# A change to a kernel

A Trainium2 kernel in raw Bass. Each change is traced through the code before it is run; then its result is given, and at the end why.

## The inputs

From the reference program:

~~~python
D_MODEL = 1024
BATCH = 1
SEQ = 256
DEPTH = 2
HEAD_DIM = 64
ATTN_SCALE = HEAD_DIM ** -0.5
SWA_HEADS = D_MODEL // 128
SWA_KV_HEADS = SWA_HEADS // 4
SWA_GROUP = SWA_HEADS // SWA_KV_HEADS
SWA_WINDOW = 128
SWA_BLOCK = 128
SC_WIDTH = D_MODEL // 2
SC_KSIZE = 3
MOBA_HEADS = D_MODEL // 128
MOBA_BLOCK = 256
MOBA_TOPK = 3
MOBA_QCHUNK = 32
N_ALIBI_HEADS = SWA_HEADS + MOBA_HEADS
FFN_HIDDEN = -(-8 * D_MODEL // (3 * 256)) * 256
ALPHA = (2 * DEPTH) ** 0.25
BETA = (8 * DEPTH) ** -0.25
LN_EPS = 1e-5
A_Q = SWA_HEADS * HEAD_DIM
A_KV = SWA_KV_HEADS * HEAD_DIM
C_QKV = MOBA_HEADS * HEAD_DIM
PROJ_SIZES = (A_Q, A_KV, A_KV,
              SC_WIDTH, SC_WIDTH, SC_WIDTH,
              C_QKV, C_QKV, C_QKV,
              D_MODEL, D_MODEL, D_MODEL)
PROJ_SPLITS = tuple(int(s) for s in np.cumsum(PROJ_SIZES)[:-1])
PROJ_WIDTH = int(sum(PROJ_SIZES))
CTX_LEN = 256
GRID_W = 64
EPS = 1e-6
HALF = 0.5
D_FF = 2816
N_ADA = 9
CONV_CH = 384
CONV_K = 31
N_HEADS = 8
def setup_inputs(seed=0):
    out = dict(first_inputs(seed))
    for name, value in second_inputs(seed + 1).items():
        if name != "x":
            out[name + "_2"] = value
    return out
def setup_inputs(seed=0):
    import zlib
    import numpy as np
    out = dict(_drawn_inputs(seed))
    spreads = {}
    factors = {'attn_sinks': 8.0,
     'ctx_2': 4.66,
     'g_ffn1_2': 8.0,
     'g_mix_2': 8.0,
     'b_dw_2': 32.433,
     'ln_g_conv_2': 46.503,
     'ln_b_conv_2': 51.507,
     'b_pw_conv_2': 32.049,
     'g_qnorm_2': 8.0,
     'w_uq_2': 2.749,
     'g_kvnorm_2': 8.0,
     'b_fourier_2': 31.445,
     'b_bgate_2': 24.105,
     'g_ffn2_2': 8.0,
     'g_final_2': 7.764}
    for name, (base, spread) in spreads.items():
        noise = np.random.default_rng([zlib.crc32(name.encode()), seed]).standard_normal(out[name].shape)
        drawn = base * np.exp(spread * noise) if base else spread * noise
        out[name] = jnp.asarray(drawn.astype(out[name].dtype))
    for name, factor in factors.items():
        out[name] = (out[name] * factor).astype(out[name].dtype)
    return out
~~~

## The kernel

This version passes the check below. Parts that the changes do not touch are left out, as marked.

~~~python
from contextlib import ExitStack
import numpy as np
import concourse.bass as bass
from concourse import mybir
ALU = mybir.AluOpType
ACT = mybir.ActivationFunctionType
F32 = mybir.dt.float32
F32R = mybir.dt.float32r
AX_X = mybir.AxisListType.X
P = 128
L = 2
D = 1024
DT = D // P
S = 256
QT = S // P
HD = 64
H = 8
FF = 2816
# ... lines 19 to 24 stand in the diff
SLOTS = 4
SLOT = 8 * P
NADA = 9
CT = 3
TAPS = 31
PAD = TAPS // 2
ROPE = 32
QK = HD + ROPE
QLT, KVT = 3, 2
FG = 4
SLOPES = [2.0 ** (-8.0 * (i + 1.0) / (2 * H)) for i in range(2 * H)]
# ... lines 36 to 85 left out
class Tally:
    def __init__(self, eng, sem):
        self.eng, self.sem, self.n, self.per, self.it = eng, sem, 0, 0, 0
    def add(self, ins, k=1):
        ins.then_inc(self.sem, k)
        self.n += k
        return ins
    def wait(self, k=0):
        self.n += k
        self.eng.wait_ge(self.sem, self.n + self.per * self.it)
# ... lines 96 to 129 left out
def program(nc, xT, ctxT, w_stream, w_ada, c_d, par1_d, par2_d, cst0_d, cst1_d, cst2_d, dft_d, out):
    plan = Plan()
    U = plan.start
    T2 = 2 * S
    with ExitStack() as ctx:
        def sem(name):
            return ctx.enter_context(nc.semaphore(name))
        def sb(where, name, shape, dt=F32):
            return where.enter_context(nc.sbuf_tensor(name, shape, dt))
        raw = sb(ctx, "raw", [P, SLOTS, SLOT])
        whi = sb(ctx, "whi", [P, SLOTS, SLOT], F32R)
        wlo = sb(ctx, "wlo", [P, SLOTS, SLOT], F32R)
        cst0 = sb(ctx, "cst0", [P, NCST0])
        cst2 = sb(ctx, "cst2", [P, NCST2])
        par2 = sb(ctx, "par2", [P, NPAR2])
        mod = sb(ctx, "mod", [P, L, NADA * DT, 2])
        h = sb(ctx, "h", [P, DT, T2])
        cs = sb(ctx, "cs", [P, 2, D])
# ... lines 148 to 153 stand in the diff
        gates = sb(one, "gates", [P, 24, S])
        qa = sb(one, "qa", [P, 4, S])
        ka = sb(one, "ka", [P, S])
        va = sb(one, "va", [P, QT, P])
        qc = sb(one, "qc", [P, 4, S])
        kc = sb(one, "kc", [P, 4, S])
        vc = sb(one, "vc", [P, QT, 4 * P])
        bbb = sb(one, "bbb", [P, 12, S])
        x1 = sb(one, "x1", [P, DT, S])
        x1hi = sb(one, "x1hi", [P, DT, S], F32R)
        x1lo = sb(one, "x1lo", [P, DT, S], F32R)
        y1hi = sb(one, "y1hi", [P, 12, S], F32R)
        y1lo = sb(one, "y1lo", [P, 12, S], F32R)
        lg = sb(one, "lg", [P, 2 * H, S])
        pt1 = sb(one, "pt1", [P, 2, QT * S])
# ... lines 169 to 174 stand in the diff
        yhi = sb(two, "yhi", [P, 9, T2], F32R)
        ylo = sb(two, "ylo", [P, 9, T2], F32R)
        big1 = sb(two, "big1", [P, DT, T2])
        big2 = sb(two, "big2", [P, DT, T2])
        vt = sb(two, "vt", [P, 4, T2])
        vpad = sb(two, "vpad", [P, CT, 2, S + 2 * PAD])
        acc = sb(two, "acc", [P, CT, T2])
        pp = sb(two, "pp", [P, 4, T2])
# ... lines 183 to 185 left out
        def over(name, before, shape, dt):
# ... lines 187 to 200 left out
        banks = [ctx.enter_context(nc.psum_tensor(f"bank{b}", [P, 512], F32)) for b in range(SLOTS)]
        aux = ctx.enter_context(nc.psum_tensor("aux", [P, 4, 512], F32))
        banks += [aux[:, b, :] for b in range(4)]
        def p1(name, l, n):
            at, _ = PAR1[name]
            return par1[:, at + l * n:at + (l + 1) * n]
# ... lines 207 to 211 left out
        dist = {k: cst1[:, CST1[f"dist_{k}"][0]:CST1[f"dist_{k}"][0] + QT * S] for k in "ac"}
# ... lines 213 to 216 left out
        s_used = sem("unit_used")
# ... lines 218 to 222 left out
        s_const = sem("constants_landed")
        s_c = sem("c_landed")
# ... lines 225 to 227 left out
        s_val = sem("dve_value_ready")
        s_dop = sem("dve_operand_ready")
        s_split = sem("act_split_ready")
        s_sread = sem("scores_read")
        s_prob = sem("probs_ready")
        s_outv = sem("out_ready")
        s_aval = sem("act_value_ready")
        s_mid = sem("first_block_out")
        s_ahi = sem("act_high_ready")
# ... lines 237 to 242 left out
        s_score = sem("scores_ready")
        s_turned = sem("probs_turned")
# ... lines 245 to 260 left out
        def after(u):
            return s_free[u % SLOTS], plan.freed(u) + 1
# ... lines 263 to 266 left out
        def _(sp):
            used = Tally(sp, s_used)
            def load(u, it=0, per=0):
                if u >= SLOTS:
                    sp.wait_ge(s_low, u - SLOTS + 1 + per * it)
# ... lines 272 to 276 left out
                sp.dma_start(raw[:, u % SLOTS, 0:n], src.rearrange("(p n) -> p n", p=P)).then_inc(s_land[u % SLOTS], 16)
            def run(u0, n, per):
                iters = n // per
                if iters > 1:
                    with sp.Fori(0, iters - 1) as i:
                        for j in range(per):
                            load(u0 + j, i, per)
                for u in range(u0 + max(iters - 1, 0) * per, u0 + n):
                    load(u)
# ... lines 286 to 301 stand in the diff
            for m in range(DT):
                sp.wait_ge(s_outv, m + 1)
                sp.dma_start(out[:, m * S:(m + 1) * S], big1[:, m, S:T2]).then_inc(s_out, 16)
            sp.wait_ge(s_out, 16 * DT)
        @block.gpsimd
# ... lines 307 to 312 stand in the diff
                    stage, j = free[name]
                    pool.wait_ge(*after(U[stage] + j))
                if name == "fup100":
                    pool.wait_ge(s_mid, DT)
                def load(r, i):
                    n = P * D
                    at = (first + r) * n
                    src = w_ada[at:at + n] if i is None else w_ada[bass.ds(per * n * i + at, n)]
# ... lines 321 to 332 left out
        def _(act):
            val, stat, turned, head = (Tally(act, s) for s in (s_val, s_stat, s_turned, s_head))
            sc = nc.scalar
            def high(u, it=0, per=0):
                if u >= plan.units:
                    return
                act.wait_ge(s_land[u % SLOTS], 16 * (u // SLOTS + 1) + 16 * (per // SLOTS) * it)
                if u >= SLOTS:
                    act.wait_ge(s_used, u - SLOTS + 1 + per * it)
                n = plan.kt[u] * P
                sc.copy(whi[:, u % SLOTS, 0:n], raw[:, u % SLOTS, 0:n]).then_inc(s_high, 1)
            def stream(u0, n, per, evac, tallies=()):
                iters = n // per
                def body(i):
                    for j in range(per):
                        high(u0 + j + 2, i, per)
                        evac(j, i)
                repeat(act, iters - 1, body, tallies)
                for j in range(per):
                    high(u0 + n - per + j + 2)
                    evac(j, iters - 1)
            def done(u0, j, i, per):
                act.wait_ge(s_used, u0 + j + per * i + 1)
            def bank(u0, j):
                return banks[(u0 + j) % SLOTS]
            def read(u0, j):
                return s_free[(u0 + j) % SLOTS]
            high(0)
            high(1)
# ... lines 362 to 377 stand in the diff
                        b = banks[6 + n % 2]
                        sc.copy(pt1[:, n % 2, 0:S], b[:, 0:S])
                        sc.copy(pt1[:, n % 2, S + P:2 * S], b[:, S + P:2 * S]).then_inc(s_pt, 1)
                    if n >= 1 and n % 2 == 0:
                        head.wait(1)
                        sc.copy(y1hi[:, y0 + n // 2 - 1, :], banks[n // 2 - 1][:, 0:S]).then_inc(s_ahi, 1)
            def hidden(stage, c, c0, c1, sg, hid, ht):
                u0 = U[f"{stage}{c}"]
                sc.preload_act_table(ACT.Silu)
                def evac(j, i):
                    k = j // 2
                    if j % 2 == 0:
                        done(u0, j, i, 4)
                        sc.activation(sg(k)[:, c0:c1], bank(u0, j)[:, c0:c1], ACT.Silu).then_inc(read(u0, j), 1)
                    else:
                        act.wait_ge(*after_at(u0, j, i, 4))
                        sc.copy(ht[:, 2 * i + k, c0:c1], hid(k)[:, c0:c1]).then_inc(s_ahi, 1)
                stream(u0, plan.count[f"{stage}{c}"], 4, evac)
            def norm1(g, b, last):
                sc.preload_act_table(ACT.Sqrt)
                for m in range(0, DT, 2):
                    val.wait(1)
                    sc.activation(lg[:, m:m + 2, :], x1[:, m:m + 2, :], ACT.Square).then_inc(s_nsq, 1)
                stat.wait(1)
                sc.activation(tok[:, 1, 0:QT], aux[:, 0:QT, 0], ACT.Sqrt, bias=ln_eps, scale=1.0 / D).then_inc(s_aval, 1)
                for m in range(DT):
                    if m % 2 == 0:
                        val.wait(1)
                    gm, bm = g[:, m:m + 1], b[:, m:m + 1]
                    if last:
                        sc.activation(h[:, m, S:T2], lg[:, m, :], ACT.Identity, bias=bm, scale=gm).then_inc(s_mid, 1)
                    else:
                        sc.activation(x1hi[:, m, :], lg[:, m, :], ACT.Identity, bias=bm, scale=gm)
                        sc.activation(x1[:, m, :], lg[:, m, :], ACT.Identity, bias=bm, scale=gm).then_inc(s_ahi, 1)
            for l in range(L):
# ... lines 413 to 415 left out
                for j in range(18):
                    high(u0 + j + 2)
                    done(u0, j, 0, 0)
                    if j == 5 or j >= 14:
                        v = va[:, :, :] if j == 5 else vc[:, :, (j - 14) * P:(j - 13) * P]
                        sc.copy(v, bank(u0, j)[:, 0:S].rearrange("p (t c) -> p t c", t=QT)).then_inc(read(u0, j), 1)
                    else:
                        sc.copy(dst[j], bank(u0, j)[:, 0:S]).then_inc(read(u0, j), 1)
                u1 = U[f"bbb{l}"]
                def evac_b(j, i):
                    done(u1, j, i, 4)
# ... lines 427 to 441 stand in the diff
                        sc.copy(x1hi[:, 4 * i + j // 3, :], lg[:, 3 + (j // 3) % 2, :]).then_inc(s_ahi, 1)
                stream(U[f"merge{l}"], 24, 12, evac_m, [(val, 4)])
                stream(U[f"out{l}"], 8, 4, lambda j, i: None)
                norm1(p1("ln1_g", l, DT), p1("ln1_b", l, DT), False)
                for c, n in enumerate(CHUNKS):
                    hidden(f"up{l}", c, 0, S, lambda k: lg[:, k, :], lambda k: lg[:, 2 + k, :], y1hi)
                    stream(U[f"down{l}{c}"], 8, 4, lambda j, i: None)
                norm1(p1("ln2_g", l, DT), p1("ln2_b", l, DT), l == L - 1)
            act.wait_ge(s_mid, DT)
            def square(m, c0, u0):
                if u0:
                    act.wait_ge(*after(u0 + m))
# ... lines 454 to 459 left out
            def norm2(l, which, c0, ready):
# ... lines 461 to 464 left out
                sc.activation(tok[:, 1, c0 // P:4], aux[:, c0 // P:4, 0], ACT.Sqrt, bias=rms_eps,
                              scale=1.0 / D).then_inc(s_aval, 1)
                if which is None:
                    return
                for m in range(DT):
                    val.wait(1)
                    for s in range(c0 // S, 2):
                        cols = slice(s * S, (s + 1) * S)
                        ins = sc.activation(uhi[:, m, cols], big1[:, m, cols], ACT.Identity,
                                            bias=mods(l, 3 * which)[:, m, s:s + 1])
                    ins.then_inc(s_ahi, 1)
# ... lines 476 to 482 left out
            def attention2(l, s):
# ... lines 484 to 486 left out
                def exp(n):
                    val.wait(1)
                    sc.activation(pp[:, n % 2, 0:nk], score_bank[n % 3][:, 0:nk], ACT.Exp, bias=small[:, 1, n:n + 1],
                                  scale=QK ** -0.5, accum_out=small[:, 2, n:n + 1]).then_inc(s_aval, 1)
                exp(0)
                exp(1)
                for n in range(N + 1):
# ... lines 494 to 506 left out
                    if s and n == LN_AT + 4:
                        act.wait_ge(s_cvar, l + 1)
                        sc.activation(cdev[:, c0:T2], banks[3][:, c0:T2], ACT.Sqrt, bias=rms_eps,
                                      scale=1.0 / (CT * P)).then_inc(s_cdev, 1)
                        sc.preload_act_table(ACT.Exp)
                    if s and n == LN_AT + 7:
                        lng, lnb = p2("ln_g", l, CT), p2("ln_b", l, CT)
                        for m in range(CT):
                            act.wait_ge(s_scaled, CT * l + m + 1)
                            sc.activation(ychi[:, m, c0:T2], acc[:, m, c0:T2], ACT.Silu, bias=lnb[:, m:m + 1],
                                          scale=lng[:, m:m + 1])
                            sc.activation(acc[:, m, c0:T2], acc[:, m, c0:T2], ACT.Silu, bias=lnb[:, m:m + 1],
                                          scale=lng[:, m:m + 1]).then_inc(s_chigh, 1)
            for l in range(L):
# ... lines 521 to 526 left out
                for j in range(16):
# ... lines 528 to 546 left out
                    if j == 8:
                        stat.wait(1)
                        sc.activation(rs2, banks[4][:, :], ACT.Sqrt, bias=rms_eps,
                                      scale=1.0 / (KVT * P)).then_inc(s_aval, 1)
                        stat.wait(1)
                        sc.activation(rs3[:, c0:T2], banks[5][:, c0:T2], ACT.Sqrt, bias=rms_eps,
                                      scale=1.0 / (QLT * P)).then_inc(s_aval, 1)
# ... lines 554 to 597 left out
                def evac_g2(j, i):
                    if j % 2 == 0:
                        br, m = j % 6 // 2, 2 * i + j // 6
                        done(u3, j, i, 12)
                        sc.activation(pp[:, br, c0:T2], bank(u3, j)[:, c0:T2], ACT.Sigmoid,
                                      bias=bg[:, bass.ds(br * DT + m, 1)]).then_inc(read(u3, j), 1)
# ... lines 604 to 612 left out
        def _(dve):
            ve = nc.vector
            step = Tally(dve, s_dve)
            aval, ahi, mean, score, nsq = (Tally(dve, s) for s in (s_aval, s_ahi, s_mean, s_score, s_nsq))
            def low(u, it=0, per=0):
                if u >= plan.units:
                    return
                dve.wait_ge(s_high, u + 1 + per * it)
                n = plan.kt[u] * P
                ve.tensor_tensor(wlo[:, u % SLOTS, 0:n], raw[:, u % SLOTS, 0:n],
                                 whi[:, u % SLOTS, 0:n].bitcast(F32), ALU.subtract).then_inc(s_low, 1)
            def stream(u0, n, per, evac, tallies=()):
                iters = n // per
                def body(i):
                    for j in range(per):
                        low(u0 + j + 2, i, per)
                        evac(j, i)
                repeat(dve, iters - 1, body, tallies)
                for j in range(per):
                    low(u0 + n - per + j + 2)
                    evac(j, iters - 1)
            def done(u0, j, i, per):
                dve.wait_ge(s_used, u0 + j + per * i + 1)
            def bank(u0, j):
                return banks[(u0 + j) % SLOTS]
            def read(u0, j):
                return s_free[(u0 + j) % SLOTS]
            def rest(dst, src, hi):
                ve.tensor_tensor(dst, src, hi.bitcast(F32), ALU.subtract).then_inc(s_split, 1)
            def chained(ins):
                step.add(ins)
                step.wait()
            nothing = lambda j, i: None
            low(0)
            low(1)
# ... lines 648 to 654 stand in the diff
                    if o * 4 // (2 * per) != j:
                        continue
                    r, s = o // 2, o % 2
                    if s == 0:
                        dve.wait_ge(s_ada_land[r], 16 * i + 16 * (loads[r] + 1))
                    if o == 0 and not (isinstance(i, int) and before + i == 0):
                        dve.wait_ge(s_ada_mod, i + before)
                    if not (isinstance(i, int) and first + o + i == 0):
                        dve.wait_ge(s_ada_sum, 2 * per * i + (2 * first + o))
                    out_ = waste2 if name[0] == "f" else waste1
                    ve.tensor_tensor_reduce(out_, ring(name)[r],
                                            cs[:, s, :].rearrange("p (a b) -> p a b", a=out_.shape[1]), 1.0, 0.0,
                                            ALU.mult, ALU.add, sums[:, o:o + 1]).then_inc(s_ada_sum, 1)
                if j == 3:
                    dve.wait_ge(s_ada_sum, 2 * per * i + 2 * (first + per))
                    ve.tensor_tensor(
                        mod[:, :, :, :].rearrange("p l t s -> p (l t) s")[:, bass.ds(per * i + first, per), :],
# ... lines 672 to 715 stand in the diff
                            ins = ve.tensor_scalar(bbb[:, 8 + j, :], bbb[:, j, :], wk, None, ALU.mult)
                        else:
# ... lines 718 to 727 stand in the diff
                def evac(j, i):
                    k = j // 2
                    if j % 2:
                        dve.wait_ge(*after_at(u0, j - 1, i, 4))
                        done(u0, j, i, 4)
                        ve.tensor_tensor(hid(k)[:, c0:c1], sg(k)[:, c0:c1], bank(u0, j)[:, c0:c1],
                                         ALU.mult).then_inc(read(u0, j), 1)
                        ahi.wait(1)
                        rest(lo[:, 2 * i + k, c0:c1], hid(k)[:, c0:c1], hi[:, 2 * i + k, c0:c1])
# ... lines 737 to 739 left out
            def diagonal(dst, value, n):
                ve.tensor_tensor(dst.rearrange("p (t c) -> p t c", t=n), ident.unsqueeze(1).to_broadcast([P, n, P]),
                                 value.unsqueeze(2).to_broadcast([P, n, P]), ALU.mult).then_inc(s_dop, 1)
            def norm1(last):
                mean.wait(1)
                for m in range(0, DT, 2):
                    ve.scalar_tensor_tensor(x1[:, m:m + 2, :], banks[6][:, 0:S].unsqueeze(1).to_broadcast([P, 2, S]),
                                            -1.0 / D, x1[:, m:m + 2, :], ALU.mult, ALU.add).then_inc(s_val, 1)
# ... lines 748 to 751 left out
                ve.tensor_tensor(lg[:, 0, :], lg[:, 0, :], lg[:, 1, :], ALU.add).then_inc(s_dop, 1)
                aval.wait(1)
# ... lines 754 to 756 left out
                for m in range(0, DT, 2):
                    ve.tensor_tensor(lg[:, m:m + 2, :], x1[:, m:m + 2, :],
                                     banks[7][:, 0:S].unsqueeze(1).to_broadcast([P, 2, S]), ALU.mult).then_inc(s_val, 1)
                if last:
                    return
                for m in range(DT):
                    ahi.wait(1)
                    rest(x1lo[:, m, :], x1[:, m, :], x1hi[:, m, :])
            def residual1(u0, first, last=True):
                def evac(j, i):
                    done(u0, j, i, 4)
                    m = 4 * i + j
                    if first:
                        ins = ve.scalar_tensor_tensor(x1[:, m, :], x1[:, m, :], ALPHA, bank(u0, j)[:, 0:S],
                                                      ALU.mult, ALU.add)
                    else:
                        ins = ve.tensor_tensor(x1[:, m, :], x1[:, m, :], bank(u0, j)[:, 0:S], ALU.add)
                    ins.then_inc(read(u0, j), 1)
                    if last and m:
                        dve.wait_ge(*after(u0 + m))
                        if m > 1:
                            step.wait()
                        ins = ve.tensor_tensor(xsum, x1[:, 0, :] if m == 1 else xsum, x1[:, m, :], ALU.add)
                        if m < DT - 1:
                            step.add(ins)
                        else:
                            ins.then_inc(s_dop, 1)
                stream(u0, 8, 4, evac)
            for l in range(L):
# ... lines 786 to 795 stand in the diff
                    done(u0, j, i, 12)
                    ve.tensor_tensor(lg[:, br, :], gates[:, br * DT + m, :], bank(u0, j)[:, 0:S],
                                     ALU.mult).then_inc(read(u0, j), 1)
                    if br == 2:
                        dve.wait_ge(*after_at(u0, j, i, 12))
                        mg = lg[:, 3 + (j // 3) % 2, :]
                        chained(ve.tensor_tensor(lg[:, 0, :], lg[:, 0, :], lg[:, 1, :], ALU.add))
                        ve.tensor_tensor(mg, lg[:, 0, :], lg[:, 2, :], ALU.add).then_inc(s_val, 1)
                        ahi.wait(1)
                        rest(x1lo[:, m, :], mg, x1hi[:, m, :])
                stream(u0, 24, 12, evac_m, [(ahi, 4), (step, 4)])
# ... lines 807 to 813 left out
            def norm2(l, which, c0):
# ... lines 815 to 822 left out
                aval.wait(1)
# ... lines 824 to 828 left out
                if which is None:
                    for m in range(DT):
                        ve.scalar_tensor_tensor(big1[:, m, c0:T2], h[:, m, c0:T2], p2("g_final", 0, DT)[:, m:m + 1],
                                                rms, ALU.mult, ALU.mult).then_inc(s_outv, 1)
                    return
                halves = [(s, slice(s * S, (s + 1) * S)) for s in range(c0 // S, 2)]
                for m in range(DT + 2):
                    if m < DT:
                        for s, cols in halves:
                            ins = ve.scalar_tensor_tensor(big1[:, m, cols], h[:, m, cols], scl[:, which, m, s:s + 1],
                                                          banks[4][:, cols], ALU.mult, ALU.mult)
                        ins.then_inc(s_val, 1)
                    if m >= 2:
                        ahi.wait(1)
                        for s, cols in halves:
                            ins = ve.scalar_tensor_tensor(ulo[:, m - 2, cols], big1[:, m - 2, cols],
# ... lines 845 to 847 left out
            def add_square(m, c0):
# ... lines 849 to 851 left out
                if m:
                    ins = ve.tensor_tensor(big1[:, 0, c0:T2], big1[:, 0, c0:T2], big1[:, m, c0:T2], ALU.add)
# ... lines 854 to 857 left out
            def update(u0, c0, gate, c1=None):
                def evac(j, i):
                    done(u0, j, i, 4)
                    m = 4 * i + j
                    for s in range(c0 // S, 2):
                        cols = slice(s * S, (s + 1) * S)
                        ins = ve.scalar_tensor_tensor(h[:, m, cols], bank(u0, j)[:, cols], gate(m, s), h[:, m, cols],
# ... lines 865 to 869 left out
            def ffn2(l, f, c0):
                for c, n in enumerate(CHUNKS):
                    hidden(f"fup{f}{l}", c, c0, T2, lambda k: pp[:, k, :], lambda k: pp[:, 2 + k, :], yhi, ylo)
                    if c == 0:
                        part = {"1": 2, "2": 8}[f]
# ... lines 875 to 879 left out
            class Convolution:
                def __init__(self, l, c0):
                    self.l, self.c0, self.at, self.last = l, c0, 0, [0] * CT
                def taps(self, n):
                    w, b = p2("w_dw", self.l, TAPS * CT), p2("b_dw", self.l, CT)
                    for _ in range(min(n, TAPS * CT - self.at)):
# ... lines 886 to 892 left out
                        else:
                            ins = ve.scalar_tensor_tensor(a, v, wk, a, ALU.mult, ALU.add)
# ... lines 895 to 900 left out
            def attention2(l, s, conv):
# ... lines 902 to 904 left out
                def bias(n):
# ... lines 906 to 909 left out
                def scale(n):
# ... lines 911 to 949 left out
            for l in range(L):
# ... lines 951 to 1025 left out
                def evac_m2(j, i):
# ... lines 1027 to 1031 left out
                    bias = by[br][:, bass.ds(m, 1)] if br in by else 0.0
# ... lines 1033 to 1051 left out
        def _(pe):
            te = nc.tensor
            split, sq, dop, aop, prob, pt = (Tally(pe, s) for s in (s_split, s_sq, s_dop, s_aop, s_prob, s_pt))
# ... lines 1055 to 1076 left out
            def spread(bank_, diagonal):
                dop.wait(1)
                te.matmul(bank_, ones, diagonal, start=True, stop=True).then_inc(s_mean, 1)
            def unit(u0, j, i, per, hi, lo, c0, c1):
                u = u0 + j
                pe.wait_ge(s_low, u + 1 + per * i)
                if plan.freed(u):
                    pe.wait_ge(s_free[u % SLOTS], plan.freed(u) + per // SLOTS * i)
                out_ = banks[u % SLOTS][:, c0:c1]
                for k in range(plan.kt[u]):
                    w = slice(k * P, (k + 1) * P)
                    te.matmul(out_, whi[:, u % SLOTS, w], hi(k)[:, c0:c1], start=k == 0, stop=False)
                    te.matmul(out_, whi[:, u % SLOTS, w], lo(k)[:, c0:c1], start=False, stop=False)
                    ins = te.matmul(out_, wlo[:, u % SLOTS, w], hi(k)[:, c0:c1], start=False,
                                    stop=k == plan.kt[u] - 1)
                ins.then_inc(s_used, 1)
            def unit_v(u, hi, lo, tt):
                pe.wait_ge(s_low, u + 1)
                pe.wait_ge(s_free[u % SLOTS], plan.freed(u))
# ... lines 1096 to 1104 left out
                ins.then_inc(s_used, 1)
            def stream(u0, n, per, hi, lo, c0, c1, ready=False):
                iters = n // per
                first = 0
                if ready:
                    two_units(u0, lambda k: hi(0, k), lambda k: lo(0, k), c0, c1)
                    for j in range(2, per):
                        unit(u0, j, 0, 0, lambda k: hi(j, k), lambda k: lo(j, k), c0, c1)
                    first = 1
                def body(i):
                    for j in range(per):
# ... lines 1116 to 1132 stand in the diff
                    te.matmul(b[r, 0:S], v[:, 0, c * HD:(c + 1) * HD], pt1[:, hh % 2, 0:S], start=True, stop=False)
                    ins = te.matmul(b[r, P:S], v[:, 1, c * HD:(c + 1) * HD], pt1[:, hh % 2, S + P:2 * S],
# ... lines 1135 to 1150 stand in the diff
                    if hh:
                        outputs(hh - 1)
            def norm1():
                spread(banks[6][:, 0:S], xsum)
                by_token(lg[:, 0, :], 0, QT)
                spread(banks[7][:, 0:S], rs1)
            for l in range(L):
                u0 = U[f"qkv{l}"]
                hi_, lo_ = (lambda k: x1hi[:, k, :]), (lambda k: x1lo[:, k, :])
                two_units(u0, hi_, lo_, 0, S)
                for j in range(2, 18):
                    if j == 5 or j >= 14:
                        unit_v(u0 + j, hi_, lo_, QT)
# ... lines 1164 to 1175 stand in the diff
                norm1()
                for c, n in enumerate(CHUNKS):
                    stream(U[f"up{l}{c}"], 2 * n, 4, x1h, x1l, 0, S, ready=c == 0)
                    stream(U[f"down{l}{c}"], 8, 4, tile(y1hi), tile(y1lo), 0, S, ready=True)
                norm1()
            u2h, u2l = tile(uhi), tile(ulo)
            def add_up(bank_, n, c0, src):
                for m in range(n):
                    sq.wait(1)
                    ins = te.matmul(bank_[:, c0:T2], ones, src(m)[:, c0:T2], start=m == 0, stop=m == n - 1)
# ... lines 1186 to 1190 left out
            def attention2(l, s):
# ... lines 1192 to 1194 left out
                def scores(n):
                    hh, qt = n // QT, n % QT
# ... lines 1197 to 1199 left out
                    te.matmul(score_bank[n % 3][:, 0:nk], big1[0:QK, hh, q0:q0 + P], big2[0:QK, hh, 0:nk],
                              start=True, stop=True).then_inc(s_score, 1)
                def turn_(n):
# ... lines 1203 to 1205 left out
                    ins.then_inc(s_turned, 1)
                def outputs(n):
                    pt.wait(1)
                    hh, qt = n // QT, n % QT
                    if n % 4 == 0 and n >= 8:
                        split.wait(1)
# ... lines 1212 to 1342 left out
def constants():
# ... lines 1344 to 1356 left out
    ar, ac = (t // 64)[:, None] * inv, (t % 64)[:, None] * inv
# ... lines 1358 to 1367 left out
def layouts(a):
# ... lines 1369 to 1371 left out
    sinks = np.broadcast_to(a["attn_sinks"].reshape(1, L, H, 1), (P, L, H, QT)).reshape(P, -1)
    par1 = np.concatenate([by_feature(a[n]) for n in ("ln1_g", "ln1_b", "ln2_g", "ln2_b", "conv_w")] +
                          [sinks], 1)
    par2 = np.concatenate([by_feature(a[n + "_2"]) for n in
# ... lines 1376 to 1395 left out
~~~

## The check

Each version is built for the chip and then run in the instruction-level simulator with its race detector on. The run must end, and the outputs must be finite and agree with the reference within bounds. A version can fail by a data race, a semaphore race, a deadlock, NaN or inf, wrong values, a read of memory that it has not written, or a refusal by the build. The simulator fills memory that was never written with NaN and refuses most reads of bytes that still belong to an earlier tile. The race detector takes semaphore waits and drains, with what follows from them, as order. Queue order serves between TensorE's matmuls and transposes, except in the row-tile case below; on another engine it does not order a compute instruction's write after an earlier compute instruction's read, whatever the distance. It also counts as data races, when nothing orders them, two engines on one PSUM bank and 32-partition quadrant, reads included; two matmuls from different row tiles of one tiling mode into one bank and quadrant; and two Pool instructions in which different Q7 cores both read or both write the same 16 partitions, the cores being counted from each operand's start partition. A wait on an engine's compute instruction covers its earlier compute instructions. Most reads of SBUF or PSUM bytes last written under another tensor's name are refused, padding included.

## Change 1, to the kernel above

~~~diff
--- before.py
+++ after.py
@@ -19,6 +19,8 @@
 FT = FF // P
 CHUNKS = [8, 8, FT - 16]
 ALPHA = (2 * L) ** 0.25
+CONV_AT = 2
+SCORES_AT = [8, 10, 12, 14, 16, 18, 20, 22]
 LN_AT = 8
 LN_EPS = 1e-5
 EPS = 1e-6
@@ -148,6 +150,7 @@
         sums = sb(ctx, "ada_sums", [P, 8])
         tok = sb(ctx, "tok", [P, 2, 4])
         small = sb(ctx, "small", [P, 5, H * QT])
+        smallc = sb(ctx, "smallc", [P, 3, H * QT])
         ident, ones = cst0[:, 0:P], cst0[:, P:2 * P]
         ln_eps, rms_eps = cst0[:, 2 * P:2 * P + 1], cst0[:, 2 * P + 1:2 * P + 2]
         one = ExitStack()
@@ -169,6 +172,10 @@
         par1 = sb(one, "par1", [P, NPAR1])
         cst1 = sb(one, "cst1", [P, NCST1])
         one.close()
+        with ExitStack() as place:
+            sb(place, "lgc_ahead", [P, 24 * S + 4 * S + S + QT * P + 2 * 4 * S + QT * 4 * P + 12 * S + DT * S])
+            lgc = sb(place, "lgc", [P, 2 * H, S])
+        logits = {"a": lg, "c": lgc}
         two = ExitStack()
         uhi = sb(two, "uhi", [P, DT, T2], F32R)
         ulo = sb(two, "ulo", [P, DT, T2], F32R)
@@ -286,16 +293,17 @@
             sp.dma_start(x1[:, :, :], xT.rearrange("p (t s) -> p t s", t=DT)).then_inc(s_x, 16)
             for u in range(SLOTS):
                 load(u)
-            sp.dma_start(par1[:, :], par1_d).then_inc(s_const, 16)
-            sp.dma_start(cst0[:, :], cst0_d).then_inc(s_const, 16)
-            sp.dma_start(cst1[:, :], cst1_d).then_inc(s_const, 16)
-            sp.dma_start(cst2[:, :], cst2_d).then_inc(s_const, 16)
-            sp.dma_start(par2[:, :], par2_d).then_inc(s_const, 16)
-            sp.dma_start(h[:, :, 0:S], ctxT.rearrange("p (t s) -> p t s", t=DT)).then_inc(s_const, 16)
             for name, n in plan.count.items():
                 per = 12 if name.startswith("bm") else SLOTS
                 first = SLOTS if U[name] == 0 else 0
                 run(U[name] + first, n - first, per)
+                if name == "qkv0":
+                    sp.dma_start(par1[:, :], par1_d).then_inc(s_const, 16)
+                    sp.dma_start(cst0[:, :], cst0_d).then_inc(s_const, 16)
+                    sp.dma_start(cst1[:, :], cst1_d).then_inc(s_const, 16)
+                    sp.dma_start(cst2[:, :], cst2_d).then_inc(s_const, 16)
+                    sp.dma_start(par2[:, :], par2_d).then_inc(s_const, 16)
+                    sp.dma_start(h[:, :, 0:S], ctxT.rearrange("p (t s) -> p t s", t=DT)).then_inc(s_const, 16)
                 if name.startswith("mix"):
                     sp.wait_ge(s_used, U[name] + 1)
                     sp.dma_start(dft[:, 0:NDFT], dft_d).then_inc(s_dft, 16)
@@ -307,6 +315,7 @@
         def _(pool):
             free = {"up00": ("merge0", 23), "up10": ("merge1", 23), "fup100": ("down12", 7),
                     "fup200": ("bout0", 0), "fup110": ("fdown202", 7)}
+            pool.wait_ge(s_used, SLOTS)
             pool.dma_start(cs[:, :, :], c_d.rearrange("p (s d) -> p s d", s=2)).then_inc(s_c, 16)
             for name, (first, per, _, _) in plan.ada.items():
                 if name in free:
@@ -362,16 +371,16 @@
             act.wait_ge(s_x, 16)
             for m in range(DT):
                 sc.copy(x1hi[:, m, :], x1[:, m, :]).then_inc(s_ahi, 1)
-            act.wait_ge(s_const, 6 * 16)
-            act.wait_ge(s_c, 16)
-            sc.activation(cs[:, :, :], cs[:, :, :], ACT.Silu).then_inc(s_aval, 1)
-            def attention1(kind, y0):
+            def exp1(kind, h0):
+                sm = small if kind == "a" else smallc
+                lo = logits[kind]
                 val.wait(1)
-                for n in range(H * QT):
-                    sc.activation(lg[:, n, :], lg[:, n, :], ACT.Exp, bias=small[:, 1, n:n + 1],
-                                  scale=HD ** -0.5, accum_out=small[:, 2, n:n + 1]).then_inc(s_aval, 1)
-                if kind == "a":
+                for n in range(QT * h0, QT * (h0 + 4)):
+                    sc.activation(lo[:, n, :], lo[:, n, :], ACT.Exp, bias=sm[:, 1, n:n + 1],
+                                  scale=HD ** -0.5, accum_out=sm[:, 2, n:n + 1]).then_inc(s_aval, 1)
+                if kind == "a" and h0:
                     sc.activation(small[:, 3, :], small[:, 4, :], ACT.Exp).then_inc(s_aval, 1)
+            def outputs1(y0):
                 for n in range(H + 1):
                     if n < H:
                         turned.wait(1)
@@ -427,15 +436,23 @@
                     sc.copy(bbb[:, 4 * i + j, :], bank(u1, j)[:, 0:S]).then_inc(read(u1, j), 1)
                 stream(u1, 12, 4, evac_b)
                 u2 = U[f"gate{l}"]
-                sc.preload_act_table(ACT.Sigmoid)
-                def evac_g(j, i):
-                    done(u2, j, i, 4)
-                    sc.activation(gates[:, 4 * i + j, :], bank(u2, j)[:, 0:S], ACT.Sigmoid).then_inc(read(u2, j), 1)
-                stream(u2, 24, 4, evac_g)
-                attention1("a", 0)
-                val.wait(1)
-                sc.copy(y1hi[:, 4:8, :], bbb[:, 8:12, :]).then_inc(s_ahi, 1)
-                attention1("c", 8)
+                if l == 0:
+                    act.wait_ge(s_const, 6 * 16)
+                    act.wait_ge(s_c, 16)
+                    sc.activation(cs[:, :, :], cs[:, :, :], ACT.Silu).then_inc(s_aval, 1)
+                for j in range(24):
+                    high(u2 + j + 2)
+                    done(u2, j, 0, 0)
+                    sc.activation(gates[:, j, :], bank(u2, j)[:, 0:S], ACT.Sigmoid).then_inc(read(u2, j), 1)
+                    if j == CONV_AT + 10:
+                        val.wait(1)
+                        sc.copy(y1hi[:, 4:8, :], bbb[:, 8:12, :]).then_inc(s_ahi, 1)
+                sc.preload_act_table(ACT.Exp)
+                for kind in "ac":
+                    exp1(kind, 0)
+                    exp1(kind, 4)
+                outputs1(0)
+                outputs1(8)
                 def evac_m(j, i):
                     if j % 3 == 2:
                         val.wait(1)
@@ -648,7 +665,6 @@
             for m in range(DT):
                 ahi.wait(1)
                 rest(x1lo[:, m, :], x1[:, m, :], x1hi[:, m, :])
-            aval.wait(1)
             def ada(name, j, i):
                 first, per, loads, before = plan.ada[name]
                 for o in range(2 * per):
@@ -672,44 +688,51 @@
                         sums[:, 0:2 * per].rearrange("p (t s) -> p t s", s=2),
                         par2[:, bass.ds(per * i + (first + PAR2["b_ada"][0]), per)].unsqueeze(2)
                         .to_broadcast([P, per, 2]), ALU.add).then_inc(s_ada_mod, 1)
-            def attention1(kind, l, y0):
-                for hh in range(H):
-                    score.wait(1)
-                    slope = SLOPES[hh if kind == "a" else H + hh]
-                    step.add(ve.scalar_tensor_tensor(lg[:, 2 * hh:2 * hh + 2, :], dist[kind].rearrange("p (t s) -> p t s", t=2), -slope * HD ** 0.5,
-                                                     banks[4 + hh % 2][:, :].rearrange("p (t s) -> p t s", t=2), ALU.mult, ALU.add))
-                    step.wait()
-                    ve.tensor_reduce(small[:, 0, 2 * hh:2 * hh + 2], lg[:, 2 * hh:2 * hh + 2, :], AX_X,
-                                     ALU.max).then_inc(s_sread, 1)
-                dve.wait_ge(s_sread, sread[0] + H)
-                sread[0] += H
+            def logits1(kind, hh):
+                sm, lo = (small if kind == "a" else smallc), logits[kind]
+                score.wait(1)
+                slope = SLOPES[hh if kind == "a" else H + hh]
+                chained(ve.scalar_tensor_tensor(
+                    lo[:, 2 * hh:2 * hh + 2, :], dist[kind].rearrange("p (t s) -> p t s", t=2), -slope * HD ** 0.5,
+                    banks[4 + hh % 2][:, :].rearrange("p (t s) -> p t s", t=2), ALU.mult, ALU.add))
+                ve.tensor_reduce(sm[:, 0, 2 * hh:2 * hh + 2], lo[:, 2 * hh:2 * hh + 2, :], AX_X,
+                                 ALU.max).then_inc(s_sread, 1)
+            def biases1(kind, l, h0):
+                sread[0] += 4
+                dve.wait_ge(s_sread, sread[0])
+                r = slice(QT * h0, QT * (h0 + 4))
                 if kind == "a":
-                    sinks = p1("sinks", l, H * QT)
-                    chained(ve.tensor_scalar(small[:, 3, :], sinks, HD ** 0.5, None, ALU.mult))
-                    chained(ve.tensor_tensor(small[:, 0, :], small[:, 0, :], small[:, 3, :], ALU.max))
-                    chained(ve.tensor_scalar(small[:, 1, :], small[:, 0, :], -HD ** -0.5, None, ALU.mult))
-                    ve.tensor_tensor(small[:, 4, :], sinks, small[:, 1, :], ALU.add).then_inc(s_val, 1)
+                    sinks = p1("sinks", l, H * QT)[:, r]
+                    chained(ve.tensor_scalar(small[:, 3, r], sinks, HD ** 0.5, None, ALU.mult))
+                    chained(ve.tensor_tensor(small[:, 0, r], small[:, 0, r], small[:, 3, r], ALU.max))
+                    chained(ve.tensor_scalar(small[:, 1, r], small[:, 0, r], -HD ** -0.5, None, ALU.mult))
+                    ve.tensor_tensor(small[:, 4, r], sinks, small[:, 1, r], ALU.add).then_inc(s_val, 1)
                 else:
-                    ve.tensor_scalar(small[:, 1, :], small[:, 0, :], -HD ** -0.5, None, ALU.mult).then_inc(s_val, 1)
+                    ve.tensor_scalar(smallc[:, 1, r], smallc[:, 0, r], -HD ** -0.5, None, ALU.mult).then_inc(s_val, 1)
+            def scale1(kind):
+                sm, lo = (small if kind == "a" else smallc), logits[kind]
+                aval.wait(H * QT)
                 if kind == "a":
-                    aval.wait(H * QT + 1)
+                    aval.wait(1)
                     chained(ve.tensor_tensor(small[:, 2, :], small[:, 2, :], small[:, 3, :], ALU.add))
-                else:
-                    aval.wait(H * QT)
-                chained(ve.reciprocal(small[:, 2, :], small[:, 2, :]))
+                chained(ve.reciprocal(sm[:, 2, :], sm[:, 2, :]))
                 for hh in range(H):
                     for n in (2 * hh, 2 * hh + 1):
-                        ins = ve.tensor_scalar(lg[:, n, :], lg[:, n, :], small[:, 2, n:n + 1], None, ALU.mult)
+                        ins = ve.tensor_scalar(lo[:, n, :], lo[:, n, :], sm[:, 2, n:n + 1], None, ALU.mult)
                     ins.then_inc(s_prob, 1)
+            def outputs1(y0):
                 for j in range(H // 2):
                     ahi.wait(1)
                     rest(y1lo[:, y0 + j, :], banks[j][:, 0:S], y1hi[:, y0 + j, :])
             sread = [0]
-            def short_conv(l):
-                chained(ve.tensor_tensor(bbb[:, 0:4, :], bbb[:, 0:4, :], bbb[:, 8:12, :], ALU.mult))
-                w = p1("conv_w", l, 12)
-                for k in (2, 1, 0):
-                    d = 2 - k
+            def short_conv(l, part):
+                if part == 0:
+                    dve.wait_ge(*after(U[f"bbb{l}"] + 11))
+                    step.add(ve.tensor_tensor(bbb[:, 0:4, :], bbb[:, 0:4, :], bbb[:, 8:12, :], ALU.mult))
+                elif part < 4:
+                    w = p1("conv_w", l, 12)
+                    step.wait()
+                    k, d = 3 - part, part - 1
                     for j in range(4):
                         wk = w[:, 4 * k + j:4 * k + j + 1]
                         if d == 0:
@@ -718,10 +741,12 @@
                             ins = ve.scalar_tensor_tensor(bbb[:, 8 + j, d:S], bbb[:, j, 0:S - d], wk,
                                                           bbb[:, 8 + j, d:S], ALU.mult, ALU.add)
                         step.add(ins)
+                elif part == 4:
                     step.wait()
-                ve.tensor_tensor(bbb[:, 8:12, :], bbb[:, 8:12, :], bbb[:, 4:8, :], ALU.mult).then_inc(s_val, 1)
-                ahi.wait(1)
-                rest(y1lo[:, 4:8, :], bbb[:, 8:12, :], y1hi[:, 4:8, :])
+                    ve.tensor_tensor(bbb[:, 8:12, :], bbb[:, 8:12, :], bbb[:, 4:8, :], ALU.mult).then_inc(s_val, 1)
+                else:
+                    ahi.wait(1)
+                    rest(y1lo[:, 4:8, :], bbb[:, 8:12, :], y1hi[:, 4:8, :])
             def hidden(stage, c, c0, c1, sg, hid, hi, lo):
                 name = f"{stage}{c}"
                 u0 = U[name]
@@ -786,10 +811,27 @@
                 for u in range(U[f"qkv{l}"], U[f"qkv{l}"] + 18):
                     low(u + 2)
                 stream(U[f"bbb{l}"], 12, 4, nothing)
-                stream(U[f"gate{l}"], 24, 4, nothing)
-                attention1("a", l, 0)
-                short_conv(l)
-                attention1("c", l, 8)
+                if l == 0:
+                    dve.wait_ge(s_const, 6 * 16)
+                    aval.wait(1)
+                for j in range(24):
+                    low(U[f"gate{l}"] + j + 2)
+                    if j in range(CONV_AT, CONV_AT + 10, 2):
+                        short_conv(l, (j - CONV_AT) // 2)
+                    if j == CONV_AT + 11:
+                        short_conv(l, 5)
+                    if j in SCORES_AT:
+                        logits1("a", SCORES_AT.index(j))
+                biases1("a", l, 0)
+                biases1("a", l, 4)
+                for h0 in (0, 4):
+                    for hh in range(h0, h0 + 4):
+                        logits1("c", hh)
+                    biases1("c", l, h0)
+                scale1("a")
+                scale1("c")
+                outputs1(0)
+                outputs1(8)
                 u0 = U[f"merge{l}"]
                 def evac_m(j, i):
                     br, m = j % 3, 4 * i + j // 3
@@ -1116,17 +1158,30 @@
                         unit(u0 + first * per, j, i, per, lambda k: hi(j, k), lambda k: lo(j, k), c0, c1)
                 repeat(pe, iters - first, body, [])
             tile = lambda t: (lambda j, k: t[:, k, :])
-            pe.wait_ge(s_const, 6 * 16)
             x1h, x1l = tile(x1hi), tile(x1lo)
-            def attention1(kind, v, sr):
+            def scores1(kind, heads, before):
+                for hh in heads:
+                    if before + hh >= 2:
+                        pe.wait_ge(s_sread, before + hh - 1)
+                    g, j = (hh // 4, hh % 4) if kind == "a" else (hh % 2, hh // 2)
+                    q, k = (qa, ka[:, :]) if kind == "a" else (qc, kc[:, hh // 2, :])
+                    r = slice(HD * g, HD * g + HD)
+                    for qt in range(QT):
+                        ins = te.matmul(banks[4 + hh % 2][:, qt * S:(qt + 1) * S], q[r, j, qt * P:(qt + 1) * P],
+                                        k[r, :], start=True, stop=True)
+                    ins.then_inc(s_score, 1)
+            def outputs1(kind, v):
+                lo = logits[kind]
                 def turn_(hh):
                     prob.wait(1)
                     b = banks[6 + hh % 2]
-                    te.transpose(b[:, 0:P], lg[:, 2 * hh, 0:P], ident)
-                    te.transpose(b[:, P:S], lg[:, 2 * hh + 1, 0:P], ident)
-                    te.transpose(b[:, S + P:2 * S], lg[:, 2 * hh + 1, P:S], ident).then_inc(s_turned, 1)
+                    te.transpose(b[:, 0:P], lo[:, 2 * hh, 0:P], ident)
+                    te.transpose(b[:, P:S], lo[:, 2 * hh + 1, 0:P], ident)
+                    te.transpose(b[:, S + P:2 * S], lo[:, 2 * hh + 1, P:S], ident).then_inc(s_turned, 1)
                 def outputs(hh):
                     pt.wait(1)
+                    if kind == "c" and hh % 2 == 0:
+                        split.wait(1)
                     c = hh // 4 if kind == "a" else hh
                     r = slice(HD * (hh % 2), HD * (hh % 2) + HD)
                     b = banks[hh // 2]
@@ -1135,16 +1190,6 @@
                                     start=False, stop=True)
                     if hh % 2:
                         ins.then_inc(s_head, 1)
-                for hh in range(H):
-                    if hh >= 2:
-                        pe.wait_ge(s_sread, sr + hh - 1)
-                    g, j = (hh // 4, hh % 4) if kind == "a" else (hh % 2, hh // 2)
-                    q, k = (qa, ka[:, :]) if kind == "a" else (qc, kc[:, hh // 2, :])
-                    r = slice(HD * g, HD * g + HD)
-                    for qt in range(QT):
-                        ins = te.matmul(banks[4 + hh % 2][:, qt * S:(qt + 1) * S], q[r, j, qt * P:(qt + 1) * P],
-                                        k[r, :], start=True, stop=True)
-                    ins.then_inc(s_score, 1)
                 for hh in range(H + 1):
                     if hh < H:
                         turn_(hh)
@@ -1164,12 +1209,18 @@
                     else:
                         unit(u0, j, 0, 0, hi_, lo_, 0, S)
                 stream(U[f"bbb{l}"], 12, 4, x1h, x1l, 0, S)
-                stream(U[f"gate{l}"], 24, 4, x1h, x1l, 0, S)
+                for j in range(24):
+                    unit(U[f"gate{l}"], j, 0, 0, hi_, lo_, 0, S)
+                    if j + 1 in SCORES_AT:
+                        pe.wait_ge(*after(U[f"qkv{l}"] + 17))
+                        scores1("a", [SCORES_AT.index(j + 1)], 2 * H * l)
                 pe.wait_ge(*after(U[f"gate{l}"] + 23))
-                attention1("a", va, 2 * H * l)
+                pe.wait_ge(s_const, 6 * 16)
+                scores1("c", range(H), 2 * H * l + H)
+                split.wait(1)
+                outputs1("a", va)
+                outputs1("c", vc)
                 split.wait(4)
-                attention1("c", vc, 2 * H * l + H)
-                split.wait(1 + 4)
                 stream(U[f"merge{l}"], 24, 12, lambda j, k: y1hi[:, 4 * (j % 3) + k, :],
                        lambda j, k: y1lo[:, 4 * (j % 3) + k, :], 0, S)
                 stream(U[f"out{l}"], 8, 4, x1h, x1l, 0, S, ready=True)
~~~

### Trace

1. The hunks in order.
 - Constants: `CONV_AT = 2`, `SCORES_AT` of 8 entries.
 - `smallc` [P,3,16], 192 bytes per partition.
 - `lgc` [P,16,256], placed by address after `one.close()`; dictionary `logits`.
 - SP: the six `s_const` DMAs move behind the qkv0 loads.
 - Pool: `s_used` wait of 4 before the `cs` DMA.
 - ACT: `exp1`/`outputs1` split; const and `cs` waits move to the gate stage; gate loop unrolled with the conv copy at j=12.
 - DVE: early `aval.wait(1)` removed and moved; `logits1`, `biases1`, `scale1`, `outputs1`, `short_conv` in 6 parts, gate loop unrolled.
 - PE: const wait moved; `scores1` into the gate loop on banks 4 and 5; `outputs1` with new `split` waits.

2. Where is `lgc`? In units of S floats (1 KiB), `one` allocates gates 24, qa 4, ka 1, va 1 (QT*P=256), qc 4, kc 4, vc 4, bbb 12, x1 8: 62. `lgc_ahead` totals 24+4+1+1+8+4+12+8 = 62. `lgc` takes 62..78, exactly `x1hi` (8) and `x1lo` (8). It is therefore a deliberate overlay; y1hi is not touched. `smallc` adds 192 bytes to the persistent region; the complete total cannot be formed because NCST2 and NPAR2 are left out, and the growth is small.

3. Can DVE write `lgc` while PE still reads `x1hi`/`x1lo`? The last readers are gate units 0..23. PE then waits `after(gate+23)` and only then runs `scores1("c", ...)`. DVE's c logits follow `score.wait(1)`, the 9th score of the layer, which is incremented by a matmul behind gate unit 23. A wait on a PE instruction covers its earlier ones, and ACT's `x1hi` writes had passed to DVE through `s_ahi`. Ordered.

4. Can the return to `x1hi` in merge hit live `lgc`? The last `lgc` readers are PE transposes. ACT's `sc.copy(x1hi...)` follows `val.wait(1)`, which follows DVE's `done(u0, j, i, 12)` on a merge unit. PE issued that unit after all transposes. DVE's `x1lo` write follows the same `done`. Names: out reads each row of `x1hi`/`x1lo` only after evac_m has rewritten that row under those names; `lgc` head rows 2hh, 2hh+1 are written in full by `logits1` before reduce, exp, scale and transpose read them. Layer 1 repeats this after `norm1` rewrote x1hi/x1lo.

5. Constants late: is anything read early? The six DMAs are issued after qkv0's loads, which depend on lows of qkv units only. `ident` is first used by transposes, after PE's `wait_ge(s_const, 96)`. `dist`, `sinks` and `conv_w` are used by DVE in the gate loop, after its own wait of 96 at l=0. ACT waits 96 too. qkv and bbb use only x1 and weights, so no cycle arises. `cs`: Pool waits 4 units, ACT waits `s_c` 16, Silu increments `s_aval`, and DVE takes it with the moved `aval.wait(1)`. The removed early wait loses nothing: no `ada` call lies earlier in the printed code.

6. Gate loop trips. SCORES_AT 8 means PE computes head 0 after unit j=7, head 2 after j=11, head 7 after j=21.
 - DVE at j=2 runs part 0, waiting `after(bbb+11)`, so ACT's bbb copies are done. Parts 1..4 fall on j=4,6,8,10; k=3-part gives 2,1,0 with d=0,1,2, as before.
 - At j=8, part 3 adds 4 to `step`, then head 0's `chained` waits for all of them; harmless. Part 4 at j=10 waits `step` before its multiply.
 - Is there a deadlock at ACT j=12? Its `val.wait` needs part 4 of DVE j=10, which needs low(12), from ACT j=10, and comes before head 1, from PE after unit 9. PE unit 12 needs low(12), also DVE j=10, and head 2 needs `s_sread`>=1, from DVE j=8. DVE j=12 needs high(14), issued first in ACT j=12. DVE j=13 needs high(15), issued after ACT's conv copy, and `ahi` from that copy. All move.
 - At j=22 DVE does low(24) before head 7, whose PE scores need `s_sread`>=6 (head 5, DVE j=18). No cycle.

7. PSUM for scores. Gate units use banks 0..3, scores 4 and 5. Head hh waits `before+hh-1`, the reduce of head hh-2, which follows the chained read of that bank. a head 4 (row tile 64) follows head 2 (row tile 0) in bank 4, so the queue alone would not suffice across row tiles, but the sread wait orders them. c head 0 waits 7, covering a head 6. Layer 1: before=16, and norm1's uses of aux banks 0, 1 lie behind x1hi/x1lo splits. `qa`/`ka` are covered by `after(qkv+17)`.

8. small/smallc halves. Does ACT's exp on half 0 race with DVE's half 1? DVE writes rows 0,1,3,4 at 8:16; ACT reads row 1 at 0:8 and writes row 2 at 0:8. Disjoint. The sink exp writes row 3 over all 16 after the second `val`, whose instruction follows the chained maxima. `sread` goes 4, 8, 12, 16, then 20 in layer 1; each `biases1` waits for its reductions.

9. Counts, per layer, from the attention part.
 - `s_val`: conv, a0, a4, c0, c4; ACT waits in that order.
 - `s_aval`: 8+8+1, then 16; DVE waits 16+1, then 16.
 - `s_ahi`: conv 1, a 4, c 4 on both sides.
 - `s_split`: conv 1, a 4, c 4; PE takes 1, then 1 at c heads 0, 2, 4, 6, then 4: 9 in all.
 - `s_prob` 8+8, `s_turned` 8+8, `s_head` 4+4 match.

10. Banks 0..3 between the two outputs. c head 0 writes bank 0 after `split.wait(1)`: DVE's rest of a bank 0, itself after ACT's `y1hi` copy, so both readers are done. Merge is behind `split.wait(4)`. Gate reads of banks 0..3 are covered by `after(gate+23)`. The c transpose into bank 6 follows a outputs(6)'s `pt.wait`; bank 7 follows outputs(7)'s. `pt1` slot 0 for c follows a head 6's matmul through `turned`.

11. Does the new sequence stall? DVE does `scale1("c")` before any `outputs1` rest; it needs ACT's c exps, and ACT runs all exps before `outputs1(0)`. PE finishes c scores before a's transposes; those need only DVE reads. c outputs(0) needs DVE's first rest, needing ACT's a copy at n=2, needing PE outputs(1) of a, already past. No loop.

12. Same-engine DVE hazards: logits to reduce is `chained`; reciprocal to scale is `chained`. Layer 1's writes to lg, small and smallc follow cross-engine waits from layer 0's norms and merge. The Sigmoid preload is gone; the old Exp after Sigmoid had no preload either, and the Trainium skill's ScalarE page says a compiler pass puts a load before activations that need one. New operands are legal: ACT and DVE on SBUF/PSUM, fp32 transposes from SBUF.

13. Riskiest access: DVE's first `lgc` write over `x1hi`, closed by `score.wait(1)` on PE work issued after gate unit 23. The overlay, counts and waits all agree; what remains is the unseen ring placement and total space. Forecast: it passes.

Verdict before the run: it passes the check (chance of passing: 88 in 100).

### Result

The version passed the check.

## Why change 1 passed

A near version failed with a data race:

~~~text
PsumBankConflict: PSUM bank conflict (core 0): PE WRITE(bank0) and the earlier DVE READ(bank0) both use PSUM bank 0, partitions 0-31, and nothing orders them: the earlier instruction is DVE instruction #157 and engine PE is only synchronized with DVE instructions through #144.
Prior Instruction I-7736 : DVE TensorTensor wait:S[act_high_ready]>=10 out=[dt.float32r@y1lo_set:[[3072, 128], [1, 256]]] in=[dt.float32@bank0_set:[[512, 128], [1, 256]], dt.float32@y1hi_set:[[3072, 128], [1, 256]]] op=AluOpType.subtract  update:S[act_split_ready]++1
[cut]
~~~

From that version to this one:

~~~diff
--- before.py
+++ after.py
@@ -1218,7 +1218,8 @@
                 pe.wait_ge(s_const, 6 * 16)
                 scores1("c", range(H), 2 * H * l + H)
+                split.wait(1)
                 outputs1("a", va)
                 outputs1("c", vc)
-                split.wait(1 + 4)
+                split.wait(4)
                 stream(U[f"merge{l}"], 24, 12, lambda j, k: y1hi[:, 4 * (j % 3) + k, :],
                        lambda j, k: y1lo[:, 4 * (j % 3) + k, :], 0, S)
~~~

The easiest place to break was PSUM banks 0 to 3 between `outputs1("a", va)` and `outputs1("c", vc)`. Head outputs of kind c overwrite `banks[hh // 2]`, which DVE still reads in `rest(y1lo[:, y0 + j, :], banks[j][:, 0:S], ...)` for kind a.

`split` counts DVE rests cumulatively. Per layer the attention part gives 9: one from the short convolution, then 4 for a, then 4 for c. PE in this version takes `split.wait(1)` before `outputs1("a", va)`, which uses up the convolution's increment. The wait `if kind == "c" and hh % 2 == 0: split.wait(1)` then reaches a's rest of bank 0 at c head 0, bank 1 at head 2, and so on. `split.wait(4)` takes the rest: 1 + 4 + 4 = 9.

The near version has no wait before a and `split.wait(1 + 4)` at the end. The total is still 9, but c head 0 is met by the convolution's rest, one increment too early. The message names that pair: a PE write of bank 0 and the DVE `TensorTensor` that waits `act_high_ready >= 10`. This is 8 x1 copies, the convolution and a's first copy, so it is a's first rest, reading bank 0.

The deciding rule, in the check and on the PSUM skill page, is that two engines on one bank and quadrant must be ordered.

On a chip. No chip run of this version is shown, and a pass in the simulator leaves that open.

The trace in hindsight. The forecast was right. One clause of step 5 is false, without effect: `sinks` is read in `biases1`, which runs after the gate loop and not in it, and DVE's wait of 96 still comes before it. Steps 9 and 10 decided it: step 9 counts `s_split` as 1 + 4 + 4 in production order against PE's 1, four single waits and 4, and step 10 ties c head 0's wait to "DVE's rest of a bank 0". The near version moves only that offset and fails on that bank. The pass settles, in the build and the simulator, the doubts of step 13, "the unseen ring placement and total space", as well as step 2's growth of 192 bytes, which rested on left-out lines. Step 5's "no `ada` call lies earlier" also holds only for the printed lines.

To carry over. When a bulk semaphore wait is split into single waits inside a loop, list the increments in the order in which the producer makes them and match each wait to its increment, since a right total can hide waits that are each one increment early.
